# A change to a kernel

A Trainium2 kernel in raw Bass. Each change is traced through the code before it is run; then its result is given, and at the end why.

## The inputs

From the reference program:

~~~python
D_MODEL = 2048
BATCH = 1
SEQ = 256
DEPTH = 1
GMLP_WIDTH = 1024
GMLP_GROUPS = 8
GMLP_GROUP_DIM = GMLP_WIDTH // GMLP_GROUPS
CHUNK = 128
ATTN_HEADS = 8
HEAD_DIM = 128
ATTN_WIDTH = ATTN_HEADS * HEAD_DIM
Q_LORA_RANK = 512
IDX_HEADS = 16
IDX_HEAD_DIM = 64
IDX_ROPE_DIM = 32
INDEX_TOPK = 256
QUERY_BLOCK = 128
ROPE_THETA = 10000.0
FFN_HIDDEN = -(-8 * D_MODEL // (3 * 256)) * 256
N_MOD = 6
NORM_EPS = 1e-6
COL_UV = 0
COL_QLAT = COL_UV + 2 * GMLP_WIDTH
COL_K = COL_QLAT + Q_LORA_RANK
COL_V = COL_K + ATTN_WIDTH
COL_KIDX = COL_V + ATTN_WIDTH
COL_IDXW = COL_KIDX + IDX_HEAD_DIM
COL_GATE = COL_IDXW + IDX_HEADS
IN_COLS = COL_GATE + 2 * D_MODEL
DEPTH_2 = 2
N_A_LAYERS = DEPTH_2 // 2
N_B_LAYERS = DEPTH_2 - N_A_LAYERS
RMS_EPS = 1e-6
E_A = D_MODEL
POOL_WINDOWS = (2, 4, 8, 16)
N_POOL_GROUPS = len(POOL_WINDOWS)
POOL_GROUP_DIM = E_A // N_POOL_GROUPS
HEADS_PER_GROUP = D_MODEL // HEAD_DIM
DILATED_PAIRS = ((128, 1), (512, 4), (2048, 16))
NEG_INF = -1e30
def setup_inputs(seed=0):
    out = dict(first_inputs(seed))
    for name, value in second_inputs(seed + 1).items():
        if name != "x":
            out[name + "_2"] = value
    return out
def setup_inputs(seed=0):
    import zlib
    import numpy as np
    out = dict(_drawn_inputs(seed))
    spreads = {}
    factors = {'gmlp_ln_b': 8.0, 'kidx_ln_b': 5.438, 'norm_kv_2': 3.58, 'norm_b_2': 3.432}
    for name, (base, spread) in spreads.items():
        noise = np.random.default_rng([zlib.crc32(name.encode()), seed]).standard_normal(out[name].shape)
        drawn = base * np.exp(spread * noise) if base else spread * noise
        out[name] = __import__('jax').numpy.asarray(drawn.astype(out[name].dtype))
    for name, factor in factors.items():
        out[name] = (out[name] * factor).astype(out[name].dtype)
    return out
~~~

## The kernel

This version passes the check below. Parts that the changes do not touch are left out, as marked.

~~~python
from contextlib import ExitStack, contextmanager
import numpy as np
import concourse.bass as bass
from concourse import mybir
F32 = mybir.dt.float32
F32R = mybir.dt.float32r
BF16 = mybir.dt.bfloat16
ALU = mybir.AluOpType
ACT = mybir.ActivationFunctionType
AX_X = mybir.AxisListType.X
P = 128
TT = 2
T = TT * P
D = 2048
KD = D // P
N = 512
UNIT = 1024
RING = 4
# ... lines 19 to 36 left out
for _name, _cols in (("c", KD), ("b_mod", 96), ("g_pre_mix", KD), ("g_post_mix", KD), ("qlat_g", 4),
# ... lines 38 to 41 left out
GATE_M, SCALE_F, SHIFT_F, GATE_F = (4 * (START_BLOCKS + 4 * i) for i in range(4))
A_UNITS = 4 * 19 + 8 + 8 * 8 + 4 * 8 + 4 * 8 + FT * 16 + 4 * (FK // 2) + 4 * 20 + 3 * 32
Q_HEADS = 4
Q_TILES = HEADS2 // Q_HEADS * NG
B_UNITS = Q_TILES * 8
# ... lines 47 to 52 stand in the diff
(LATENT3, KIDX3, K3, V3, K3B, V3B, QI3, UV3, QI3B, UV3B, Q3, UU3, Q3B, UU3B, GATES0) = (
    PHASE3 + i for i in (0, 2, 3, 5, 7, 9, 11, 13, 15, 17, 19, 21, 23, 25, 27))
MERGE0, OUT0, FFN0 = GATES0 + 64, GATES0 + 96, GATES0 + 128
# ... lines 56 to 66 left out
START_LEAD = 2
START_AT = {}
for _q in range(QUARTERS - 1):
    for _kt in range(KD):
        _unit = START_LEAD + _kt * (KD - START_LEAD) // KD if _q == 0 else _kt
# ... lines 72 to 81 left out
NARROW = [q * PHASE + PHASE - 1 for q in range(QUARTERS - 1)] + [KIDX3]
TILES_BEFORE_GATES = (QUARTERS - 1) * PARTS + 12
# ... lines 84 to 103 left out
    def at(self, name, div=1):
        n = self.n.get(name, 0) // div
        step = self.steps.get(name, 0)
        if self.turn is None or not step:
            return n
        assert step % div == 0
        return self.turn * (step // div) + n
    def up(self, name, k=1, div=1):
        self.n[name] = self.n.get(name, 0) + k
        return self.at(name, div)
# ... lines 114 to 128 left out
def two_blocks(nc, x_in, fm_in, row_in, table_in, mask1_in, mask2_in, pool_in, ws_in, kidx_in,
               wa, wb, wc, out):
    with ExitStack() as ctx:
        def sem(name):
            return ctx.enter_context(nc.semaphore(name))
# ... lines 134 to 140 left out
        raw = sb("raw", [P, RING, UNIT])
        hi = sb("hi", [P, RING, UNIT], F32R)
        lo = sb("lo", [P, RING, UNIT], F32R)
# ... lines 144 to 151 left out
        modfm = sb("modfm", [P, 96])
        fA = sb("fA", [P, KD])
# ... lines 154 to 158 left out
        ones = sb("ones", [P, 1])
# ... lines 160 to 173 left out
        Hh = sb("Hh", [P, KD, T], F32R)
        Hl = sb("Hl", [P, KD, T], F32R)
        free = top[0]
        KB = 1024
# ... lines 178 to 192 left out
        xnT = sb("xnT", [P, KD, T], at=sg_at + 16 * KB)
# ... lines 194 to 213 left out
        macc = sb("macc", [P, 2, UNIT])
# ... lines 215 to 250 left out
        acc = ctx.enter_context(nc.psum_tensor("acc", [P, 4, N], F32))
        tb = ctx.enter_context(nc.psum_tensor("tb", [P, 4, N], F32))
# ... lines 253 to 256 left out
        x_tile = [sem(f"x_tile{tt}") for tt in range(TT)]
# ... lines 258 to 266 left out
        unit_split = sem("unit_split")
        hi_ready = sem("hi_ready")
# ... lines 269 to 278 left out
        in_hi = sem("in_hi")
        in_scaled = sem("in_scaled")
# ... lines 281 to 285 left out
        mod_read = sem("mod_read")
        mod_taken = sem("mod_taken")
# ... lines 288 to 312 left out
        fa_ready = sem("fa_ready")
# ... lines 314 to 322 left out
        def cols(start, n):
            return bass.ds(start, n) if not isinstance(start, int) else slice(start, start + n)
        def vec(name, k, n=1):
            return fm[:, cols(k + FM[name], n)]
        def late_sums(block):
            if block >= LATE_WIDE - 2:
                return (macc_end, macc_tok)[block % 2][:]
            return macc[:, block % 2, :]
# ... lines 331 to 338 left out
        def _(sp):
            sp.dma_start(fm[:], fm_in).then_inc(fm_loaded, 16)
            c = Counts()
            def load(src):
                s = c.slot("unit", RING)
                if c.n.get("unit", 0) >= RING:
                    sp.wait_ge(unit_split, c.at("unit") - (RING - 1))
                sp.dma_start(raw[:, s, 0:src.shape[-1]], src).then_inc(raw_loaded[s], 16)
                c.up("unit")
            def load_start(m):
                if m >= START_SLOTS:
                    sp.wait_ge(mod_used, m - START_SLOTS + 1)
                sp.dma_start(start_raw[m % START_SLOTS][:], wa[m]).then_inc(start_loaded[m % START_SLOTS], 16)
            def load_late(i):
                if i == 0:
                    sp.wait_ge(unit_used, RING + Q3B + 2)
                if i == 2:
                    sp.wait_ge(gmlp_ready, 4)
                if i >= LATE_SLOTS:
                    sp.wait_ge(mod_used, START_UNITS + i - LATE_SLOTS + 1)
                sp.dma_start(late_raw[i % LATE_SLOTS][:], wa[START_UNITS + i]).then_inc(late_loaded[i % LATE_SLOTS], 16)
            def stream(w, first, units):
                turns = (units - first) // RING
                with c.loop(sp, turns, unit=RING) as turn:
                    for j in range(RING):
# ... lines 364 to 372 stand in the diff
                    load_start(q * KD + kt)
                if unit in LATE:
                    load_late(LATE.index(unit))
# ... lines 376 to 379 left out
            for tt in range(TT):
                for i, q in enumerate((3, 2)):
                    sp.wait_ge(out_ready, 2 * tt + i + 1)
                    sp.dma_start(out[tt * P:(tt + 1) * P, q * N:(q + 1) * N], x[:, tt, q * N:(q + 1) * N]).then_inc(stored, 16)
            sp.wait_ge(stored, 3 * TT * 16)
# ... lines 385 to 390 stand in the diff
                               pattern=[[0, 8], [1, P]], channel_multiplier=-1).then_inc(ws_ready, 1)
            pool.wait_ge(rstd_ready, 3)
            for tt in range(TT):
                ins = pool.tensor_scalar(kn[:, tt, :], kx[:, tt, 0:IDIM], mv[:, tt, 0:1], rstd[:, tt:tt + 1],
                                         ALU.subtract, ALU.mult)
# ... lines 396 to 400 left out
            pool.tensor_tensor(kn[:], kn[:], both(1), ALU.add).then_inc(kn_step, 1)
# ... lines 402 to 409 left out
            pool.tensor_tensor(kd[:, :, 0:IROPE], kd[:, :, 0:IROPE], kr[:], ALU.add).then_inc(kn_step, 1)
# ... lines 411 to 414 left out
        def _(act):
            c = Counts()
            def split(units, n_wide=UNIT):
                for _ in range(units):
                    n = 4 * 80 if c.n.get("unit", 0) in NARROW else n_wide
                    c.up("raw", MODS.get(c.n.get("unit", 0), 0))
                    r, s = c.slot("raw", RING), c.slot("unit", RING)
                    act.wait_ge(raw_loaded[r], c.at("raw", RING) * 16 + 16)
                    c.up("raw")
                    act.wait_ge(unit_used, c.at("unit") + 1)
                    act.activation(hi[:, s, 0:n], raw[:, r, 0:n], ACT.Copy).then_inc(hi_ready, 1)
                    c.up("unit")
            def split_to(unit, n=UNIT):
                split(unit - c.n.get("unit", 0), n)
# ... lines 429 to 433 left out
            def take_hi(dst, k, b, gain=None, last=True):
                if gain is None:
                    ins = act.activation(dst[:, cols(k, 2), :], tb[:, b, :].rearrange("p (k t) -> p k t", k=2), ACT.Copy)
                else:
                    for j in range(2):
                        ins = act.activation(dst[:, cols(k + j, 1), :], tb[:, b:b + 1, j * T:(j + 1) * T], ACT.Copy,
                                             scale=gain(j))
# ... lines 441 to 446 left out
            def copy_tile(dst, k):
                for b in range(2):
                    act.wait_ge(tr_copy, c.up("copy"))
                    act.activation(dst[:, cols(k + 2 * b, 2), :], tb[:, b, :].rearrange("p (k t) -> p k t", k=2),
                                   ACT.Copy).then_inc(tb_free[b], 1)
            def read_out(dst_of, pair, func=ACT.Copy, scaled=False):
                for tt in range(TT):
                    ins = act.activation(dst_of(tt), acc[:, 2 * pair + tt, :], func,
                                         scale=rstd[:, tt:tt + 1] if scaled else 1.0)
                    ins.then_inc(acc_free[2 * pair + tt], 1)
            def square_tile(pair, col):
                tile_done(3)
                for tt in range(TT):
                    act.activation(junk[:, tt, :], acc[:, 2 * pair + tt, :], ACT.Square,
                                   accum_out=ssqp[:, tt, cols(col, 1)]).then_inc(evac, 1)
            def half_root(tt, base):
                act.wait_ge(half_squared, c.at("squared"))
                act.wait_ge(base_ready, base)
                act.activation(std[:, tt:tt + 1], ssqp[:, tt, 3:4], ACT.Sqrt, scale=1.0 / D, bias=var[:, tt:tt + 1])\
                    .then_inc(half_std, 1)
            def load_root():
                act.activation(best8[:, 0, 0:1], ones[:], ACT.Sqrt)
            def chunk(i):
                return slice(i * N, (i + 1) * N)
            def spread_rows(dst, rows):
                for q in rows:
                    b = 2 + q % 2
                    act.wait_ge(row_ready, c.up("row"))
                    act.activation(dst[:, q * N:(q + 1) * N], tb[:, b, :], ACT.Copy).then_inc(tb_free[b], 1)
# ... lines 476 to 483 left out
                act.wait_ge(unit_used, RING + unit + 1)
            def put_by(part):
                finished(2 + 2 * part + 1)
# ... lines 487 to 504 stand in the diff
            for tt in range(TT):
                act.wait_ge(x_tile[tt], 16)
                ins = act.activation(xn[:, tt, :], x[:, tt, :], ACT.Square, accum_out=ssq[:, tt:tt + 1])
# ... lines 508 to 510 left out
            for tt in range(TT):
                act.activation(xn[:, tt, :], x[:, tt, :], ACT.Copy, scale=rstd[:, tt:tt + 1]).then_inc(xn_ready, 1)
            for k in range(KD // 2):
                act.wait_ge(tr_copy, c.up("copy"))
                act.activation(xnT[:, 2 * k:2 * k + 2, :], tb[:, k % 3, :].rearrange("p (k t) -> p k t", k=2), ACT.Copy)\
# ... lines 516 to 523 stand in the diff
                at += n
            act.dma_start(mask1[:], mask1_in).then_inc(const_in, 16)
            for part in range(PARTS):
                split_to(2 * part + 7)
                if part == PARTS - 2:
                    scale_in(1)
                put_by(part)
            split_to(2 * PHASE - 1)
            scale_in(2)
            split_to(3 * PHASE - 1)
            scale_in(3)
            split_to(KIDX3)
            act.wait_ge(in_split, QUARTERS + 1)
# ... lines 537 to 548 left out
            act.activation(kxT[0:80, :], tb[0:80, 2, 0:T], ACT.Copy).then_inc(tb_free[2], 1)
            split_to(K3B)
            act.wait_ge(tr_copy, c.up("copy"))
            act.activation(kx[:], tb[:, 2, 0:TT * 80].rearrange("p (t n) -> p t n", t=TT), ACT.Copy).then_inc(tb_free[2], 1)
            split_to(K3B + 1)
            take_hi_tile(qlath, 0, lambda j: vec("qlat_g", j))
# ... lines 555 to 569 left out
            act.activation(kT2[0:64, 0, :], tb[0:64, 2, 0:T], ACT.Copy)
            act.activation(kT2[64:128, 1, :], tb[64:128, 2, 0:T], ACT.Copy).then_inc(tb_free[2], 1)
# ... lines 572 to 593 left out
            for upto in range(GATES0 + 10, MERGE0 + 6):
# ... lines 595 to 598 left out
                if since_exp == 0 and 0 <= exp_of < HEADS1:
                    for tt, at in ((0, slice(T, T + P)), (1, slice(0, T))):
                        act.wait_ge(att_ready, c.up("att"))
                        ins = act.activation(att1[:, at], att1[:, at], ACT.Exp, bias=nmax[:, tt:tt + 1],
                                             accum_out=esum[:, tt:tt + 1])
                    ins.then_inc(exp_ready, 1)
                if since_turn == 0 and 0 <= turn_of < HEADS1:
                    act.wait_ge(tr_copy, c.up("copy"))
                    act.activation(pt1[:], tb[:, 1, 0:384], ACT.Copy).then_inc(tb_free[1], 1)
# ... lines 608 to 619 left out
            for q in range(4):
                split_to(OUT0 + 7 + q)
                act.wait_ge(row_ready, c.up("row"))
                act.activation(gm1[:, q * N:(q + 1) * N], tb[:, 2, :], ACT.Copy).then_inc(tb_free[2], 1)
            for t in range(3):
# ... lines 625 to 628 left out
                if t == 1:
                    split_to(OUT0 + 25)
                    act.wait_ge(mod_used, START_UNITS + RING_LATE)
                    act.dma_start(x[:], x_in).then_inc(x_loaded, 16)
            split_to(FFN0)
            base = c.up("base", 3) - 3
            def square_out(tt):
                act.activation(junk[:, tt, :], acc[:, 2 + tt, :], ACT.Square, accum_out=ssqp[:, tt, 3:4]).then_inc(half_squared, 1)
# ... lines 637 to 655 left out
            def scaled_hi(kt, b, at):
                return act.activation(Hh[:, kt, :], tb[:, b, at:at + T], ACT.Identity, scale=fA[:, kt:kt + 1],
                                      bias=modfm[:, SHIFT_F + kt:SHIFT_F + kt + 1])
# ... lines 659 to 706 left out
            for tt in range(TT):
# ... lines 708 to 711 left out
                act.activation(junk[:, tt, :], acc[:, 2 + tt, :], ACT.Square, accum_out=ssqp[:, tt, 3:4]).then_inc(half_squared, 1)
# ... lines 713 to 726 left out
            for kt in range(2):
                act.wait_ge(tr_split, c.up("split"))
                act.activation(Hh[:, kt, :], tb[:, kt, 0:T], ACT.Copy, scale=vec("norm_a", kt)).then_inc(first_normed, 1)
# ... lines 730 to 786 left out
            def take_queries(n):
                b, g = divmod(n, NG)
                split_to(QUERIES_AT[n] + 5)
                for bank in range(2):
                    act.wait_ge(tr_copy, c.up("copy"))
                    k = 2 * bank * NG + g
                    act.activation(qT2[b % 2][:, k:k + NG + 1:NG, :], tb[:, bank, :].rearrange("p (k t) -> p k t", k=2), ACT.Copy)\
                        .then_inc(tb_free[bank], 1)
# ... lines 795 to 801 left out
            def take_keys(head):
                split_to(SCORES_AT[head] + 3 + 4)
                act.wait_ge(tr_copy, c.up("copy"))
                act.activation(pt2[:], tb[:, 3, 0:384], ACT.Copy).then_inc(tb_free[3], 1)
# ... lines 806 to 853 left out
            for i in range(3):
                split(8)
                n = c.up(f"acc{i % 2}")
# ... lines 857 to 865 left out
            for tt in range(TT):
# ... lines 867 to 871 left out
                for q in range(2):
                    act.activation(x[:, tt, q * N:(q + 1) * N], xg[:, tt, q * N:(q + 1) * N], ACT.Copy, scale=rstd[:, tt:tt + 1])\
# ... lines 874 to 877 left out
        def _(dve):
# ... lines 879 to 882 left out
            def split(units, n_wide=UNIT):
                for _ in range(units):
# ... lines 885 to 887 left out
                    for q, kt in START_AT.get(c.n.get("unit", 0), ()):
                        start_unit(q, kt)
                    if c.n.get("unit", 0) in LATE:
                        late_unit(LATE.index(c.n["unit"]))
                    r, s = c.slot("raw", RING), c.slot("unit", RING)
                    dve.wait_ge(hi_ready, c.up("unit"))
                    dve.tensor_tensor(lo[:, s, 0:n], raw[:, r, 0:n], hi[:, s, 0:n].bitcast(F32), ALU.subtract)\
                        .then_inc(unit_split, 1)
                    c.up("raw")
            def split_to(unit, n=UNIT):
                split(unit - c.n.get("unit", 0), n)
            def tile_done(ahead=RING):
                dve.wait_ge(unit_used, c.at("unit") + (RING - ahead))
            def late_unit(i):
                block, kt = i // KD, i % KD
                dst = late_sums(block)
# ... lines 904 to 910 stand in the diff
                    else:
                        dve.wait_ge(unit_split, c.n["late"])
                if block < LATE_WIDE - 2:
# ... lines 914 to 916 left out
                else:
                    s = c.slot("raw", RING)
                    dve.wait_ge(raw_loaded[s], c.at("raw", RING) * 16 + 16)
                    w = raw[:, s, :]
                if kt == 0:
                    ins = dve.tensor_scalar(dst, w, vec("c", kt), None, ALU.mult)
                else:
                    ins = dve.scalar_tensor_tensor(dst, w, vec("c", kt), dst, ALU.mult, ALU.add)
                if block < LATE_WIDE - 2:
                    ins.then_inc(mod_used, 1)
                else:
# ... lines 928 to 939 stand in the diff
            def inverse_root():
                dve.wait_ge(std_ready, c.up("std"))
                dve.reciprocal(rstd[:], std[:]).then_inc(rstd_ready, 1)
                dve.wait_ge(rstd_ready, c.n["std"])
            def rms(n):
                dve.tensor_scalar(var[:], ssq[:], 1.0 / n, EPS, ALU.mult, ALU.add).then_inc(var_ready, 1)
# ... lines 946 to 950 left out
            def base_of(tt):
                chain(dve.tensor_reduce(ssq[:, tt], ssqp[:, tt, 0:3], AX_X, ALU.add))
                dve.tensor_scalar(var[:, tt], ssq[:, tt], 1.0 / D, EPS, ALU.mult, ALU.add).then_inc(base_ready, 1)
            def chunk(i):
                return slice(i * N, (i + 1) * N)
            def sum_squares(parts=4):
                chain(dve.tensor_reduce(ssq[:], ssqp[:, :, 0:parts], AX_X, ALU.add))
            def layer_norm_stats(src, chunks):
# ... lines 959 to 965 left out
                dve.tensor_scalar(var[:], mv[:, :, 1:2].rearrange("p t a -> p (t a)"), EPS, None, ALU.add)\
                    .then_inc(var_ready, 1)
                inverse_root()
            def rotate(pair, dst, heads, dim, half, cos, sin, width=N, src=None):
# ... lines 970 to 972 left out
                for tt in range(TT):
                    at, tmp, o = h4(src(tt) if src else acc[:, 2 * pair + tt, 0:width]), h4(sgt[:, tt, 0:width]), h4(dst(tt))
# ... lines 975 to 981 left out
                    if src is None:
                        ins.then_inc(acc_free[2 * pair + tt], 1)
                for tt in range(TT):
                    tmp, o = h4(sgt[:, tt, 0:width]), h4(dst(tt))
                    ins = dve.tensor_tensor(o[:, :, 0:rot], o[:, :, 0:rot], tmp[:, :, 0:rot], ALU.add)
# ... lines 987 to 989 left out
            def take_lo(dst, src_hi, k, b, gain=None, last=True):
                if gain is None:
                    ins = dve.tensor_tensor(dst[:, cols(k, 2), :], tb[:, b, :].rearrange("p (k t) -> p k t", k=2),
                                            src_hi[:, cols(k, 2), :].bitcast(F32), ALU.subtract)
                else:
                    for j in range(2):
                        ins = dve.scalar_tensor_tensor(dst[:, cols(k + j, 1), :], tb[:, b:b + 1, j * T:(j + 1) * T], gain(j),
                                                       src_hi[:, cols(k + j, 1), :].bitcast(F32), ALU.mult, ALU.subtract)
                if last:
                    ins.then_inc(tb_free[b], 1)
            def take_lo_tile(dst, src_hi, k, gain=None, banks=(0, 1)):
                for i, b in enumerate(banks):
                    dve.wait_ge(tr_hi, c.up("hi"))
                    take_lo(dst, src_hi, k + 2 * i, b, gain and (lambda j, i=i: gain(2 * i + j)))
            def masked_scores(att, parts, tokens):
                for dst, scores, mask, free in parts:
                    ins = dve.scalar_tensor_tensor(dst, scores, SCALE, mask, ALU.mult, ALU.add)
# ... lines 1007 to 1011 left out
                    ins = dve.tensor_reduce(nmax[:, tt:tt + 1], att[:, at], AX_X, ALU.max, negate=True)
                    ins.then_inc(att_ready, 1)
                    dve.wait_ge(att_ready, c.up("att"))
# ... lines 1015 to 1021 stand in the diff
                s = m % START_SLOTS
                dve.wait_ge(start_loaded[s], 16 * (m // START_SLOTS + 1))
                if kt == 0:
                    ins = dve.tensor_scalar(dst, start_raw[s][:], vec("c", kt), None, ALU.mult)
                else:
                    ins = dve.scalar_tensor_tensor(dst, start_raw[s][:], vec("c", kt), dst, ALU.mult, ALU.add)
# ... lines 1028 to 1039 stand in the diff
                    ins = dve.tensor_scalar(h_now[:, j, :], xnT[:, j, :], fA[:, j:j + 1], modfm[:, 4 + j:5 + j], ALU.mult, ALU.add)
                chain(ins)
                dve.wait_ge(in_hi, i + 1)
                dve.tensor_tensor(Hl[:, k:k + 2, :], h_now[:, k:k + 2, :], Hh[:, k:k + 2, :].bitcast(F32), ALU.subtract)\
                    .then_inc(in_split, 1)
            def start_lo(q):
                dve.wait_ge(in_hi, q + 2)
                dve.tensor_tensor(Hl[:, 4 * q:4 * q + 4, :], xnT[:, 4 * q:4 * q + 4, :], Hh[:, 4 * q:4 * q + 4, :].bitcast(F32), ALU.subtract)\
                    .then_inc(in_split, 1)
# ... lines 1049 to 1063 stand in the diff
                dve.wait_ge(unit_used, RING + last + 1)
                for tt in range(TT):
                    dve.wait_ge(acc_free[2 * (part % 2) + tt], part // 2 + 2)
                    dve.tensor_tensor(part_at(part, tt), acc[:, 2 * pair + tt, :], part_at(part, tt), ALU.add)                        .then_inc(acc_free[2 * pair + tt], 1)
# ... lines 1068 to 1071 left out
            for q in range(1, QUARTERS - 1):
# ... lines 1073 to 1089 left out
            add_part(QUARTERS - 1, 0, 0, K3 + 1)
            for tt in range(TT):
                dve.wait_ge(acc_free[tt], (QUARTERS - 1) * PARTS // 2 + 2)
            rotate(None, lambda tt: tok[:, 1, tt, :], 4, HD, HD // 2, ropeC, ropeS, src=lambda tt: part_at(0, tt))
            split_to(V3B)
            take_lo_tile(qlatl, qlath, 0, lambda j: vec("qlat_g", j))
            split_to(V3B + 1)
            add_part(QUARTERS - 1, 2, 1, V3 + 1)
# ... lines 1098 to 1101 left out
            add_part(QUARTERS - 1, 1, 0, K3B + 1)
            split_to(QI3 + 2)
            add_part(QUARTERS - 1, 3, 1, V3B + 1)
            split_to(UV3 + 1)
            for tt in range(TT):
                dve.wait_ge(acc_free[tt], (QUARTERS - 1) * PARTS // 2 + 3)
# ... lines 1108 to 1118 left out
            def add_uv(part):
                last = UV3 + 4 * (part - 4) + 1
                add_part(QUARTERS - 1, part, 1, last)
# ... lines 1122 to 1129 left out
            for i in range(IH):
# ... lines 1131 to 1141 left out
                else:
                    ins = dve.scalar_tensor_tensor(score[:, keys[tt]], rl[:, tt, 0:w], weight(0), score[:, keys[tt]],
                                                   ALU.mult, ALU.add)
                chain(ins)
                dve.scalar_tensor_tensor(score[:, keys[tt]], rl[:, tt, w:2 * w], weight(1), score[:, keys[tt]],
                                         ALU.mult, ALU.add).then_inc(relu_read, 1)
# ... lines 1148 to 1152 left out
            for tt in range(TT):
                ins = dve.scalar_tensor_tensor(z[:, tt, 0:GW], z[:, tt, 0:GW], mv[:, tt, 0:1], ln_g[:], ALU.subtract, ALU.mult)
# ... lines 1155 to 1212 left out
            for k in range(6):
                split_to(TURN0 + k + 5)
                dve.wait_ge(tr_hi, c.up("hi"))
# ... lines 1216 to 1234 left out
            for k in range(2):
                split_to(MERGE0 + k + 5)
                dve.wait_ge(tr_hi, c.up("hi"))
# ... lines 1238 to 1243 left out
            def gated_tile(dst, gains, pair, col):
                for tt in range(TT):
                    dve.wait_ge(evac, c.up("evac"))
                    dve.tensor_tensor(dst[:, tt, cols(col, N)], acc[:, 2 * pair + tt, :], gains[:, cols(col, N)], ALU.mult)\
                        .then_inc(acc_free[2 * pair + tt], 1)
# ... lines 1249 to 1264 left out
            def add_out(tt):
                dve.wait_ge(half_squared, c.up("squared"))
                dve.tensor_tensor(mix[:, tt, 3 * N:], acc[:, 2 + tt, :], gm1[:, 3 * N:], ALU.mult).then_inc(acc_free[2 + tt], 1)
                half_inverse(rstd, tt)
                dve.wait_ge(acc_free[2 + tt], TILES_BEFORE_OUT // 2 + 3)
                for i in range(4):
                    dve.scalar_tensor_tensor(x[:, tt, chunk(i)], mix[:, tt, chunk(i)], rstd[:, tt:tt + 1], x[:, tt, chunk(i)],
                                             ALU.mult, ALU.add).then_inc(x2_ready, 1)
# ... lines 1273 to 1297 left out
            dve.wait_ge(tr_hi, c.up("hi"))
# ... lines 1299 to 1301 left out
            for k in range(1, KD // 2):
                dve.wait_ge(tr_hi, c.up("hi"))
# ... lines 1304 to 1308 left out
            def hidden(n, units=16):
                split(units - 2)
                tile_done(2)
                for tt in range(TT):
                    dve.tensor_tensor(tok[:, 0, tt, :], acc[:, 2 + tt, :], sgt[:, tt, :], ALU.mult).then_inc(acc_free[2 + tt], 1)
# ... lines 1314 to 1328 left out
            def add_chunk(tt, i):
                dve.scalar_tensor_tensor(x[:, tt, chunk(i)], fmix[:, tt, chunk(i)], rstd[:, tt:tt + 1], x[:, tt, chunk(i)],
                                         ALU.mult, ALU.add).then_inc(x3_ready, 1)
            def take_pair(k):
                dve.wait_ge(tr_hi, c.up("hi"))
                take_lo(Hl, Hh, 2 * k, (k + 1) % 4, lambda j: vec("norm_a", 2 * k + j))
            for tt in range(TT):
# ... lines 1336 to 1338 left out
                dve.tensor_tensor(fmix[:, tt, 3 * N:], acc[:, 2 + tt, :], gm2[:, 3 * N:], ALU.mult).then_inc(acc_free[2 + tt], 1)
# ... lines 1340 to 1344 left out
            for kt in range(2):
                dve.wait_ge(first_normed, kt + 1)
                dve.scalar_tensor_tensor(Hl[:, kt, :], tb[:, kt, 0:T], vec("norm_a", kt), Hh[:, kt, :].bitcast(F32),
                                         ALU.mult, ALU.subtract).then_inc(tb_free[kt], 1)
# ... lines 1349 to 1374 left out
            with c.loop(dve, 2, unit=16, raw=16, hi=4) as i:
                for e in range(2):
# ... lines 1377 to 1382 left out
                    for b in range(2):
                        k = t * 4 + 2 * b
                        dve.wait_ge(tr_hi, c.up("hi"))
# ... lines 1386 to 1497 left out
            for tt in range(TT):
# ... lines 1499 to 1502 left out
                dve.tensor_tensor(x[:, tt, n], acc[:, 2 + tt, :], x[:, tt, n], ALU.add).then_inc(acc_free[2 + tt], 1)
# ... lines 1504 to 1509 left out
        def _(pe):
            c = Counts()
            pe.sem_inc(unit_used, RING)
            pe.sem_inc(mod_read, 2)
# ... lines 1514 to 1516 left out
            def products(dst, h, l, k, s, kts, n, first, last):
                for i in range(kts):
                    for tt in range(TT):
                        a, b = h[:, k + i, tt * P:(tt + 1) * P], l[:, k + i, tt * P:(tt + 1) * P]
                        w = slice(i * n, (i + 1) * n)
                        pe.matmul(dst(tt), a, hi[:, s, w], start=first and i == 0, stop=False)
                        pe.matmul(dst(tt), a, lo[:, s, w], start=False, stop=False)
                        mm = pe.matmul(dst(tt), b, hi[:, s, w], start=False, stop=last and i == kts - 1)
                mm.then_inc(unit_used, 1)
            def open_tile(pair, n=N):
                for tt in range(TT):
                    pe.wait_ge(acc_free[2 * pair + tt], c.at(f"acc{pair}") + 1)
                c.up(f"acc{pair}")
                return lambda tt: acc[:, 2 * pair + tt, 0:n]
            def unit(dst, h, l, k, kts, n, first, last):
                s, u = c.slot("unit", RING), c.n.get("unit", 0)
                c.up("raw", 1 + MODS.get(u, 0))
                c.up("unit")
                pe.wait_ge(unit_split, c.at("raw"))
# ... lines 1536 to 1538 left out
            def tile(h, l, pair, units, n=N, kts=2, k=0, dst=None, before={}, after={}):
                if dst is None:
                    dst = open_tile(pair, n)
# ... lines 1542 to 1547 left out
            def tile_by_halves(h, l, pair, units):
                dst = open_tile(pair)
# ... lines 1550 to 1552 left out
                for i in range(units - RING, units):
                    held.append((i, c.slot("unit", RING), c.up("raw")))
                    c.up("unit")
                for tt in range(TT):
                    for i, s, split in held:
                        if tt == 0:
                            pe.wait_ge(unit_split, split)
                        for j in range(2):
                            a, b = h[:, 2 * i + j, tt * P:(tt + 1) * P], l[:, 2 * i + j, tt * P:(tt + 1) * P]
                            w = slice(j * N, (j + 1) * N)
                            pe.matmul(dst(tt), a, hi[:, s, w], start=False, stop=False)
                            pe.matmul(dst(tt), a, lo[:, s, w], start=False, stop=False)
                            mm = pe.matmul(dst(tt), b, hi[:, s, w], start=False, stop=i == units - 1 and j == 1)
# ... lines 1566 to 1569 left out
            def keep_warm(bank, n, h, l):
                for _ in range(n):
                    pe.matmul(acc[:, bank, :], h[:, 0, 0:P], l[:, 0:2, :].rearrange("p k t -> p (k t)"), start=True, stop=True)
            def read_out(pair):
                for tt in range(TT):
                    pe.wait_ge(acc_free[2 * pair + tt], c.at(f"acc{pair}") + 1)
# ... lines 1576 to 1595 left out
            def late_sum(block):
                if block == 0:
                    pe.wait_ge(relu_ready, IH)
                if block // 2 < LATE_WIDE - 2:
# ... lines 1600 to 1606 stand in the diff
                ins.then_inc(mod_read, 1)
                c.up("late")
            def spread(src, rows):
# ... lines 1610 to 1613 left out
                        ins = pe.transpose(tb[:, b, j * P:(j + 1) * P], src(4 * q + j).to_broadcast([P, P]), ident[:])
                    ins.then_inc(row_ready, 1)
            pe.wait_ge(ident_loaded, 16)
# ... lines 1617 to 1625 stand in the diff
                transpose_pair(lambda tt, j: xn[:, tt, (2 * k + j) * P:(2 * k + j + 1) * P], k % 3, tr_copy)
            def latent(q):
                for i in range(2):
                    if q == 0:
                        pe.wait_ge(in_split, i + 1)
                    unit(lambda tt: tb[:, tt, :], Hh, Hl, 4 * q + 2 * i, 2, N, q == i == 0, q == QUARTERS - 1 and i == 1)
            def index_unit(q):
                s, u = c.slot("unit", RING), c.n.get("unit", 0)
                c.up("raw", 1 + MODS.get(u, 0))
                c.up("unit")
                pe.wait_ge(unit_split, c.at("raw"))
                for i in range(4):
                    w, k = slice(i * 80, (i + 1) * 80), 4 * q + i
                    last = q == QUARTERS - 1 and i == 3
                    pe.matmul(tb[0:80, 2, 0:T], hi[:, s, w], Hh[:, k, :], start=q == i == 0, stop=False)
                    pe.matmul(tb[0:80, 2, 0:T], lo[:, s, w], Hh[:, k, :], start=False, stop=False)
                    mm = pe.matmul(tb[0:80, 2, 0:T], hi[:, s, w], Hl[:, k, :], start=False, stop=last)
                mm.then_inc(unit_used, 1)
            def part_tile(q, pair, before={}, after={}):
                dst = open_tile(pair)
# ... lines 1646 to 1661 left out
            for q in range(QUARTERS - 1):
# ... lines 1663 to 1692 left out
            q3 = QUARTERS - 1
            pe.wait_ge(in_split, QUARTERS + 1)
# ... lines 1695 to 1738 left out
            def output(head):
                taken(1)
                fill(2)
                vh = lambda tt: v[:, tt, cols(head * HD, HD)]
# ... lines 1743 to 1789 left out
            for t in range(3):
                tile(mergedh, mergedl, t % 2, 8, before={6: split_now} if t == 0 else {}, after=hooks if t == 0 else {})
            assert LATE_SUMS[2 * (LATE_WIDE - 2) - 1] < FFN0 - RING
# ... lines 1793 to 1799 stand in the diff
                    pe.wait_ge(xn_ready, TT + (3 if k < 2 else 4))
                else:
                    pe.wait_ge(xs_ready, 1 if k < 6 else 2)
# ... lines 1803 to 1826 left out
            with c.loop(pe, FT - FFN_MOD, unit=16, raw=16, acc0=1, acc1=1, tb0=1, tb1=1):
# ... lines 1828 to 1833 left out
            for t in range(4):
                if t == 0:
                    tile(hidh, hidl, 0, FK // 2, before={FK // 2 - 2: split_now}, after={1: last_hidden, 3: lambda: spread(lambda j: fG[:, j:j + 1], (2, 3))})
                elif t < 3:
# ... lines 1838 to 1844 stand in the diff
            def turn_x3(k):
                pe.wait_ge(x3_ready, 4 + k // 2 + 1)
                b = (k + 1) % 4
# ... lines 1848 to 1858 left out
            def pooling_group(g, before={}, after={}):
                def pooled():
                    pe.wait_ge(pool_loaded, 16)
                    read_out(0)
                    for b in range(2):
                        fill(2 + b)
                        for j in range(2):
                            us = lambda s: u[:, s, (2 * b + j) * P:(2 * b + j + 1) * P]
                            m = lambda at, n: poolM[:, cols(g, 1), at:at + n].rearrange("p a t -> p (a t)")
# ... lines 1868 to 1882 left out
            with c.loop(pe, 3, unit=20, raw=20, acc0=1, acc1=1, tb0=1, tb1=1, tb2=2, tb3=2) as g:
                pooling_group(g + 1, after={1: last_group})
            with c.loop(pe, 2, unit=16, raw=16, acc0=1, acc1=1, tb0=2, tb1=2):
# ... lines 1886 to 1896 left out
            with c.loop(pe, 3, unit=16, raw=16, acc0=1, acc1=1, tb0=1, tb1=1, tok=1):
# ... lines 1898 to 1972 left out
def _layout(a):
    w_mod, b_mod = a["w_mod"][0], a["b_mod"][0]
# ... lines 1975 to 1978 left out
    late = [m * D + b * UNIT for m in (gate_m, scale_f, shift_f, gate_f) for b in range(2)]
    wmod += [w_mod[:, at:at + UNIT].reshape(KD, P, UNIT) for at in late]
    b_mod = np.concatenate([b_mod[at:at + N] for at in blocks] + [b_mod[at:at + UNIT] for at in late])
# ... lines 1982 to 2017 left out
    stream, at, first = [wmod[0:RING_MODS], wa[0:min(MODS)]], RING_MODS, min(MODS)
    for unit in sorted(MODS):
        stream += [wa[first:unit], wmod[at:at + 1]]
        at, first = at + 1, unit
# ... lines 2022 to 2042 left out
~~~

## The check

Each version is built for the chip and then run in the instruction-level simulator with its race detector on. The run must end, and the outputs must be finite and agree with the reference within bounds. A version can fail by a data race, a semaphore race, a deadlock, NaN or inf, wrong values, a read of memory that it has not written, or a refusal by the build. The simulator fills memory that was never written with NaN and refuses most reads of bytes that still belong to an earlier tile. The race detector takes semaphore waits and drains, with what follows from them, as order. Queue order serves between TensorE's matmuls and transposes, except in the row-tile case below; on another engine it does not order a compute instruction's write after an earlier compute instruction's read, whatever the distance. It also counts as data races, when nothing orders them, two engines on one PSUM bank and 32-partition quadrant, reads included; two matmuls from different row tiles of one tiling mode into one bank and quadrant; and two Pool instructions in which different Q7 cores both read or both write the same 16 partitions, the cores being counted from each operand's start partition. A wait on an engine's compute instruction covers its earlier compute instructions. Most reads of SBUF or PSUM bytes last written under another tensor's name are refused, padding included.

## Change 1, to the kernel above

~~~diff
--- before.py
+++ after.py
@@ -47,6 +47,7 @@
 C_UNITS = 64
 QUARTERS = 4
 START_UNITS = QUARTERS * KD
+SUMS = QUARTERS + 1
 PHASE = 19
 PARTS = 8
 PHASE3 = (QUARTERS - 1) * PHASE
@@ -364,9 +365,10 @@
                         load(w[bass.ds(turn * RING + (first + j), 1)].rearrange("a p n -> (a p) n"))
                 for i in range(first + turns * RING, units):
                     load(w[i])
-            for tt in range(TT):
-                sp.dma_start(x[:, tt, :], x_in[:, tt, :]).then_inc(x_tile[tt], 16)
             for m in range(KD):
+                if m in (2, 4):
+                    tt = m // 2 - 1
+                    sp.dma_start(x[:, tt, :], x_in[:, tt, :]).then_inc(x_tile[tt], 16)
                 load_start(m)
             for unit in range(FFN0):
                 for q, kt in START_AT.get(unit, ()):
@@ -385,6 +387,8 @@
         @block.gpsimd
         def _(pool):
             pool.memset(ones[:], 1.0).then_inc(memory_set, 1)
+            pool.wait_ge(hi_ready, 1)
+            pool.tensor_tensor(lo[:, 0, :], raw[:, 0, :], hi[:, 0, :].bitcast(F32), ALU.subtract).then_inc(unit_split, 1)
             pool.wait_ge(row_loaded, 4 * 16)
             pool.memset(kT2[:], 0.0).then_inc(memory_set, 1)
             pool.affine_select(out=wsT[:], in_=wsT[:], compare_op=ALU.is_ge, fill=0.0, base=0,
@@ -487,18 +491,21 @@
                 for tt in range(TT):
                     b = 2 * (part % 2) + tt
                     act.activation(part_at(part, tt), acc[:, b, :], ACT.Copy).then_inc(acc_free[b], 1)
+            def scaled_in(k, dst):
+                shift = 8 * (k // 4) + 4 + k % 4
+                return act.activation(dst[:, k, :], xnT[:, k, :], ACT.Identity, scale=fA[:, k:k + 1], bias=modfm[:, shift:shift + 1])
+            def scale_pair(i):
+                act.wait_ge(fa_ready, i + 1)
+                for k in (2 * i, 2 * i + 1):
+                    ins = scaled_in(k, Hh)
+                ins.then_inc(in_hi, 1)
             def scale_in(q):
-                act.wait_ge(fa_ready, q + 1)
+                act.wait_ge(fa_ready, q + 2)
                 for k in range(4 * q, 4 * q + 4):
-                    shift = 8 * q + 4 + k % 4
-                    ins = act.activation(Hh[:, k, :] if q == 0 else xnT[:, k, :], xnT[:, k, :], ACT.Identity,
-                                         scale=fA[:, k:k + 1], bias=modfm[:, shift:shift + 1])
-                    if q == 0 and k % 2 == 1:
-                        ins.then_inc(in_hi, 1)
-                if q > 0:
-                    ins.then_inc(in_scaled, 1)
-                    act.wait_ge(in_scaled, q)
-                    act.activation(Hh[:, 4 * q:4 * q + 4, :], xnT[:, 4 * q:4 * q + 4, :], ACT.Copy).then_inc(in_hi, 1)
+                    ins = scaled_in(k, xnT)
+                ins.then_inc(in_scaled, 1)
+                act.wait_ge(in_scaled, q)
+                act.activation(Hh[:, 4 * q:4 * q + 4, :], xnT[:, 4 * q:4 * q + 4, :], ACT.Copy).then_inc(in_hi, 1)
             act.dma_start(ident[:], table_in[:, 0:P]).then_inc(ident_loaded, 16)
             act.wait_ge(memory_set, 1)
             load_root()
@@ -516,8 +523,10 @@
                     .then_inc(tb_free[k % 3], 1)
             for b in range(3):
                 act.wait_ge(tb_free[b], 1 + len(range(b, KD // 2, 3)))
-            split_to(START_LEAD)
-            scale_in(0)
+            split_to(1)
+            scale_pair(0)
+            split_to(2)
+            scale_pair(1)
             at = P
             for dst, n in ((ropeC, TT * HD), (ropeS, TT * HD), (iropeC, TT * IROPE), (iropeS, TT * IROPE)):
                 act.dma_start(dst[:], table_in[:, at:at + n].rearrange("p (a b) -> p a b", a=TT)).then_inc(const_in, 16)
@@ -904,7 +913,7 @@
                 if kt == 0:
                     summed = 2 * (block - 1 if block < LATE_WIDE - 2 else LATE_WIDE - 2)
                     if summed > 0:
-                        dve.wait_ge(mod_read, QUARTERS + 2 + summed)
+                        dve.wait_ge(mod_read, SUMS + 2 + summed)
                 else:
                     if block < LATE_WIDE - 2:
                         dve.wait_ge(mod_used, START_UNITS + i)
@@ -928,12 +937,12 @@
                     ins.then_inc(unit_split, 1)
                     c.n["late"] = c.up("raw")
             def add_up_block():
-                dve.wait_ge(mod_read, c.at("took") + (QUARTERS + 2 + 1))
+                dve.wait_ge(mod_read, c.at("took") + (SUMS + 2 + 1))
                 dve.tensor_reduce(modfm[:, cols(c.at("took") * 4 + START_BLOCKS * 4, 4)],
                                   tb[:, 3, :].rearrange("p (q s) -> p q s", q=4), AX_X, ALU.add).then_inc(mod_taken, 1)
                 c.up("took")
             def add_bias(start, n):
-                dve.wait_ge(mod_taken, c.at("took") + QUARTERS)
+                dve.wait_ge(mod_taken, c.at("took") + SUMS)
                 chain(dve.tensor_tensor(modfm[:, start:start + n], modfm[:, start:start + n], vec("b_mod", start, n), ALU.add))
             def gated_gain(gate, gain):
                 dve.tensor_tensor(fG[:], modfm[:, gate:gate + KD], vec(gain, 0, KD), ALU.mult).then_inc(gate_ready, 1)
@@ -1015,7 +1024,8 @@
             def start_unit(q, kt):
                 dst = macc[:, q % 2, :]
                 if kt == 0:
-                    dve.wait_ge(mod_read, q + 1)
+                    if q > 1:
+                        dve.wait_ge(mod_read, q + 2)
                 else:
                     dve.wait_ge(mod_used, q * KD + kt)
                 m = q * KD + kt
@@ -1028,12 +1038,21 @@
                 ins.then_inc(mod_used, 1)
             h_now = sgt[:].rearrange("p t (k n) -> p (t k) n", k=2)
             def start_input(q):
-                dve.wait_ge(mod_read, 2 + q + 1)
+                dve.wait_ge(mod_read, 2 + q + 2)
                 m, k = q * 8, q * 4
                 dve.tensor_tensor(modfm[:, m:m + 8], tb[:, 3, m:m + 8], vec("b_mod", m, 8), ALU.add).then_inc(mod_taken, 1)
-                dve.wait_ge(mod_taken, q + 1)
+                dve.wait_ge(mod_taken, q + 2)
                 dve.scalar_tensor_tensor(fA[:, k:k + 4], modfm[:, m:m + 4], 1.0, vec("g_pre_mix", k, 4),
                                          ALU.add, ALU.mult).then_inc(fa_ready, 1)
+            def start_pair_input(i):
+                k = 2 * i
+                pair = lambda ap: ap.rearrange("p (s k) -> p s k", s=2)[:, :, k:k + 2]
+                dve.wait_ge(mod_read, 2 + i + 1)
+                dve.tensor_tensor(pair(modfm[:, 0:8]), pair(tb[:, 3, 0:8]), pair(vec("b_mod", 0, 8)), ALU.add).then_inc(mod_taken, 1)
+                dve.wait_ge(mod_taken, i + 1)
+                dve.scalar_tensor_tensor(fA[:, k:k + 2], modfm[:, k:k + 2], 1.0, vec("g_pre_mix", k, 2),
+                                         ALU.add, ALU.mult).then_inc(fa_ready, 1)
+                dve.wait_ge(fa_ready, i + 1)
             def start_pair(i):
                 k = 2 * i
                 for j in range(k, k + 2):
@@ -1049,15 +1068,17 @@
             dve.wait_ge(fm_loaded, 16)
             for kt in range(KD):
                 start_unit(0, kt)
-                if kt == 1:
+                if kt == 3:
                     dve.wait_ge(ssq_ready, c.up("ssq"))
                     rms(D)
             for b in range(3):
                 dve.wait_ge(tb_free[b], 1 + len(range(b, KD // 2, 3)))
-            split_to(1)
-            start_input(0)
-            dve.wait_ge(fa_ready, 1)
+            start_pair_input(0)
             start_pair(0)
+            start_pair_input(1)
+            c.up("unit")
+            c.up("raw")
+            dve.wait_ge(unit_split, 1)
             split_to(2)
             start_pair(1)
             def add_part(q, part, pair, last):
@@ -1600,7 +1621,7 @@
                     pe.wait_ge(mod_used, START_UNITS + (block // 2 + 1) * KD)
                 if block >= LATE_BLOCKS - 4:
                     taken(3)
-                pe.wait_ge(mod_taken, c.at("late") + QUARTERS)
+                pe.wait_ge(mod_taken, c.at("late") + SUMS)
                 for q in range(4):
                     at = (block % 2 * 4 + q) * P
                     ins = pe.transpose(tb[:, 3, q * P:(q + 1) * P], late_sums(block // 2)[:, at:at + P], ident[:])
@@ -1617,9 +1638,11 @@
             pe.wait_ge(memory_set, 1)
             def start_sum(q):
                 pe.wait_ge(mod_used, (q + 1) * KD)
-                for j in range(8):
+                for j in (0, 1, 4, 5, 2, 3, 6, 7) if q == 0 else range(8):
                     ins = pe.matmul(tb[:, 3, cols(q * 8 + j, 1)], macc[:, q % 2, j * P:(j + 1) * P], ones[:],
                                     start=True, stop=True)
+                    if q == 0 and j == 5:
+                        ins.then_inc(mod_read, 1)
                 ins.then_inc(mod_read, 1)
             pe.wait_ge(xn_ready, TT)
             for k in range(KD // 2):
@@ -1793,7 +1816,7 @@
             tile_by_halves(mergedh, mergedl, 1, 8)
             read_out(0)
             keep_warm(0, 27, mergedh, mergedl)
-            pe.wait_ge(mod_taken, c.at("late") + QUARTERS)
+            pe.wait_ge(mod_taken, c.at("late") + SUMS)
             split_by = []
             def turn_x(k):
                 if k < 4:
@@ -1838,7 +1861,7 @@
                     tile(hidh, hidl, t % 2, FK // 2)
                 else:
                     tile_by_halves(hidh, hidl, 1, FK // 2)
-            pe.wait_ge(mod_taken, c.at("late") + QUARTERS)
+            pe.wait_ge(mod_taken, c.at("late") + SUMS)
             read_out(0)
             keep_warm(0, 9, hidh, hidl)
             split_by = []
~~~

### Trace

**1. The hunks.**
- `SUMS = QUARTERS + 1` = 5.
- SP: the `x_tile` loads move behind `load_start` 1 and 3.
- Pool: a new `tensor_tensor` writes `lo[:, 0, :]` from `raw`, `hi`; waits on `hi_ready`, increments `unit_split`.
- ScalarE: `scale_in(0)` becomes `scale_pair(0)`, `scale_pair(1)`; touches `fa_ready`, `in_hi`, `Hh`, `xnT`, `fA`, `modfm`.
- ScalarE start: `split_to(1)`, pair 0, `split_to(2)`, pair 1.
- VectorE `late_unit`, `add_up_block`, `add_bias`: `QUARTERS` becomes `SUMS` in the `mod_read` and `mod_taken` waits.
- `start_unit`: the `mod_read` wait at `kt == 0` stays only for `q > 1`, at `q + 2`.
- `start_input` thresholds rise by one; new `start_pair_input` reads `tb[:, 3, 0:8]`.
- VectorE start: `rms` at `kt == 3`; unit 0 is skipped by count.
- TensorE: three `mod_taken` waits use `SUMS`; `start_sum(0)` is reordered and increments `mod_read` twice.

**2. Values of `mod_read`.** `pe.sem_inc(mod_read, 2)` gives 2. In `start_sum(0)` the matmuls go in the order j = 0, 1, 4, 5, 2, 3, 6, 7. The increment on j = 5 gives 3, the one on j = 7 gives 4. Then `start_sum(1)`, `(2)`, `(3)` give 5, 6, 7.
- `start_input(q)` waits for `2 + q + 2`: 5 for q = 1, 7 for q = 3. Each is the end of its own sum.
- `start_unit(2, 0)` overwrites `macc[:, 0, :]` and waits for 4, the end of sum 0. `start_unit(3, 0)` waits for 5, the end of sum 1, which read `macc[:, 1, :]`.
- The dropped waits were for 1 and 2, met by the initial increment alone; the slots of `macc` have no earlier reader for q = 0, 1.
- `add_up_block` first waits for `5 + 2 + 1` = 8, the first `late_sum` increment after 7. The counts agree.

**3. Values of `mod_taken` and `fa_ready`.** The two pairs give 1 and 2; `start_input(1..3)` give 3, 4, 5 and wait for `q + 2`. So 5 = `SUMS` marks the end of the start, as `add_bias` and TensorE now expect. `fa_ready` runs the same way: `scale_pair(i)` waits for 1, 2 and `scale_in(q)` for 3, 4, 5. `in_hi` gets 1, 2 from the pairs and 3, 4, 5 from `scale_in`, matching `i + 1` and `q + 2` in `start_pair` and `start_lo`.

**4. Indices of the pairs.** `pair` splits 8 columns as s = 2, k = 4. Pair 0 takes columns 0, 1, 4, 5; pair 1 takes 2, 3, 6, 7. `fA[:, 0:2]` needs `modfm[:, 0:2]`; `scaled_in(k)` takes `shift = 8 * (k // 4) + 4 + k % 4`: 4, 5 for pair 0, 6, 7 for pair 1, 31 for k = 15. Pair 0's columns are exactly those written up to j = 5. Every matmul has `start=True, stop=True`, so nothing accumulates and the reorder leaves the values alone. The `tensor_tensor` has one PSUM input and an fp32 SBUF output, which is legal.

**5. Is bank 3 of `tb` free of TensorE when pair 0 is read?** The reader:
`dve.wait_ge(mod_read, 2 + i + 1)` and then `dve.tensor_tensor(pair(modfm[:, 0:8]), pair(tb[:, 3, 0:8]), ...)`.
For i = 0 the wait is for 3. That value comes from `if q == 0 and j == 5: ins.then_inc(mod_read, 1)`, the fourth of eight matmuls. It covers j = 0, 1, 4, 5. The matmuls j = 2, 3, 6, 7 follow in the same loop with no wait between, and write `tb[:, 3, cols(q * 8 + j, 1)]`.

The left operand is `macc[:, 0, j * P:(j + 1) * P]`, 128 columns, so each output spans 128 partitions, all four quadrants. `tb` is `[P, 4, N]` fp32: 512 × 4 bytes = 2 KiB per index, so columns 0 to 7 of index 3 lie in one bank. The VectorE read spans the same four quadrants.

**6. Does another wait order the two?** Before the read VectorE has waited on `fm_loaded`, `start_loaded`, `mod_used`, `ssq_ready`, `std_ready`, `rstd_ready` and `tb_free[b]` for b = 0, 1, 2 at 4, 4, 3. The `tb_free` increments come from ScalarE's copies into `xnT`, which follow the `tr_copy` transposes. Those would cover j = 7 only if `start_sum(0)` stood before some transpose on TensorE. The printed loop `for k in range(KD // 2): transpose_pair(...)` has no such call and is followed by `def latent`. The call of `start_sum(0)` is in lines left out, after that loop. So these waits cover TensorE instructions that precede the sum, none inside it.

In the other direction, j = 2, 3, 6, 7 would need a wait on `mod_taken` ≥ 1. `start_sum` holds only `pe.wait_ge(mod_used, (q + 1) * KD)`, ahead of the loop. The Trainium skill, page "PSUM — Partial Sum Buffer", states that two engines on one bank and quadrant collide even at disjoint columns, and that the guard must be by bank and quadrant, not by address. The check counts this as a data race. The read of pair 0 and four TensorE writes are unordered.

For i = 1 the wait is for 4, the increment on j = 7, which covers all eight matmuls.

**7. The Pool split.** It waits for `hi_ready` ≥ 1, set by ScalarE's copy into `hi[:, 0, :]`, which itself waited on `raw_loaded[0]` and `unit_used` ≥ 1. So `raw` and `hi` are written and ordered. All operands are SBUF, start at partition 0, and each core keeps its own 16 partitions. Its neighbours are `memset(ones)` and `memset(kT2)`, other tensors. The output `lo` is float32r; the Trainium skill does not say whether Pool may write that type, so a refusal cannot be excluded or shown. The width is `UNIT`; unit 0 is not in `NARROW` (18, 37, 56, 59), so all 1024 columns of `hi` were written.

**8. Two engines now increment `unit_split`.** Could a wait for 1 be met by VectorE's increment? `dve.wait_ge(unit_split, 1)` stands before `split_to(2)`, so VectorE's first increment follows Pool's. `c.up("unit")` and `c.up("raw")` keep the slots: the next split is unit 1, slot 1, waiting for `hi_ready` ≥ 2. The skipped trip also held the `START_AT` and `LATE` hooks; the printed `START_AT` units for `_q == 0` begin at `START_LEAD` = 2, and the offset for later quarters is left out.

**9. Cycles.** SP issues starts 0, 1, `x` tile 0, starts 2, 3, `x` tile 1. `load_start(m)` may wait for `mod_used` ≥ `m - START_SLOTS + 1`, at most 3 for m = 3, which VectorE gives before its `ssq_ready` wait after `kt == 3`. ScalarE's `scale_pair(0)` needs `fa_ready` 1, given before VectorE waits on `in_hi` 1. `hi_ready` 2 comes after `scale_pair(0)` with `unit_used` ≥ 2 met by the initial 4. `fa_ready` 2 precedes VectorE's wait on `in_hi` 2. The load of raw units 0 and 1 is in lines left out; the start loads precede it and finish without it. No cycle shows.

**10. SBUF neighbours.** ScalarE pair 0 reads `fA[:, 0:2]` and `modfm` 4, 5 while VectorE writes `fA[:, 2:4]` and `modfm` 2, 3, 6, 7: disjoint bytes, and `start_pair(0)` has already waited on `in_hi` 1.

**11. Weighing.** Counts, indices and cycles close. The float32r output on Pool is an open possibility of refusal with no printed support. The fault of steps 5 and 6 is present on every schedule and comes early: VectorE reads bank 3 of `tb` after `mod_read` = 3 while matmuls j = 2, 3, 6, 7 write that bank with no order either way. The run should stop on a PSUM bank conflict reported as a data race.

Verdict before the run: it fails with a data race (chance of passing: 7 in 100).

### Result

The version failed with a data race.

~~~text
PsumBankConflict: PSUM bank conflict (core 0): DVE READ(tb) and the earlier PE WRITE(tb) both use PSUM bank 7, partitions 0-31, and nothing orders them: the earlier instruction is PE instruction #103 and engine DVE is only synchronized with PE instructions through #99.
Prior Instruction I-8354 :  PE Matmult out=[dt.float32@tb_set+1543:[[2048, 128], [1, 1]]] in=[dt.float32@ones_65_set:[[1, 128], [1, 1]], dt.float32@macc_111_set+896:[[2048, 128], [1, 128]]] start_tensor_calc=True stop_tensor_calc=True tile_size=(128, 128) tile_position=(0, 0)  update:S[mod_read]++1
Current Instruction I-4430 : DVE TensorTensor wait:S[mod_read]>=3 out=[dt.float32@modfm_58_set:[[96, 128], [4, 2], [1, 2]]] in=[dt.float32@tb_set+1536:[[2048, 128], [4, 2], [1, 2]], dt.float32@fm_57_set+16:[[252, 128], [4, 2], [1, 2]]] op=AluOpType.add  update:S[mod_taken]++1
~~~

## Trying a fix

Step 5 found it. DVE TensorTensor at mod_read>=3 reads tb+1536 in PSUM bank 7, synchronized through PE #99, the j = 5 matmul. PE #103 writes tb+1543, column 7, thus j = 7. TensorE must wait for the first mod_taken before resuming; delaying VectorE to mod_read 4 would discard the early pair.

~~~diff
--- before.py
+++ after.py
@@ -1644,4 +1644,5 @@
                     if q == 0 and j == 5:
                         ins.then_inc(mod_read, 1)
+                        pe.wait_ge(mod_taken, 1)
                 ins.then_inc(mod_read, 1)
             pe.wait_ge(xn_ready, TT)
~~~

The j = 2, 3, 6, 7 matmuls now follow VectorE's first PSUM read; its second read already waits for mod_read 4. No count changes. Reaching mod_taken 1 needs all start transposes copied, so a cycle would arise only if the left-out call of start_sum(0) preceded them; nearly a hundred earlier TensorE instructions make that unlikely. A fault hidden behind this early stop, in the Pool split or a left-out count, is the main remaining risk. Chance of passing: 86 in 100.

The patched version passed the check.

The run confirms that the added `pe.wait_ge(mod_taken, 1)` removes the conflict without a cycle; the version was not run on a chip. The patch cures the fault: TensorE writes the bank again only after VectorE's first read. It gives up the overlap of that read with the matmuls j = 2, 3, 6, 7, and keeps the early pair. The forecast's place for the left-out call of `start_sum(0)` was inferred; the pass agrees with it.

## Why change 1 failed

The deciding rule is in the Trainium skill, page "PSUM — Partial Sum Buffer": two engines may not use one bank and quadrant unordered, even at disjoint columns. Before the change `start_input(0)` also waited for `mod_read` 3, but the only increment of `start_sum(0)` stood on j = 7, so all eight matmuls came first. A chip would be harmed when the accesses overlap: that page reports `PSUM_COLLISION` and wrong reads (not run).

The trace in hindsight. Steps 5 and 6 decided it, and they hold. Step 6 rested on the left-out call of `start_sum(0)`; the message bears out its conclusion, since it finds no order beyond the early increment. Steps 8 and 9 rested on the left-out `START_AT` offset and the loads of raw units 0 and 1; the patched version keeps those lines and passed. The doubt of step 7 is settled for the build: Pool's float32r write to `lo[:, 0, :]` was accepted. The simulator pass settles nothing about that write on the chip. The trace named no second fault, and none showed.

To carry over. When an early semaphore increment is added in the middle of a run of matmuls so that another engine can read part of the result, check where the remaining matmuls write. If they write the same PSUM bank and quadrant, disjoint columns do not protect the read; they need another bank, another quadrant, or an order between the read and those writes, such as a wait.
